# Overlapping 8x8 window extraction at stride 4 from a batched image

A Trainium2 kernel in Tile, and a series of changes to it. Each change is traced through the code, then its result is given.

The input is held in one SBUF tile `Lt`, with channel halves, batches and four 16-row bands spread over 128 lanes; batches 8–15 (`y` 1) are stored four floats later than batches 0–7, so one copy can read window j on some lanes and j - 1 or j + 1 on others. The first channels arrive by `nc.scalar` and `nc.sync` loads staged on lanes 32–95 of `GG`, and ScalarE and VectorE copy them into `Lt`; direct loads bring the remaining channels. Each `part` or `unit` then fills one of four `G` buffers in rotation, with `stream_shuffle` fetching the next band's rows for windows that cross a band. `part` buffers leave by an indexed scatter alone; a `unit` sends its middle 64 lanes (48 of them when the window crosses a band) by `nc.sync` and its outer lanes by a scatter whose index is beyond the bound on every lane to be dropped. Dependencies on `Lt` and `GG` are tracked from the accesses, while `free` removes the ordering between output stores because their rows are meant to be disjoint.

## The reference

~~~python
import numpy as np
def setup_inputs():
    batch, c, h, w = (16, 64, 64, 64)
    window_size = 8
    stride = 4
    return {'x': np.random.randn(batch, c, h, w).astype(np.float32), 'window_size': window_size, 'stride': stride}
def reference(x: np.ndarray, window_size: int, stride: int) -> np.ndarray:
    batch, c, h, w = x.shape
    n_h = (h - window_size) // stride + 1
    n_w = (w - window_size) // stride + 1
    result = np.zeros((batch, n_h, n_w, c, window_size, window_size), dtype=np.float32)
    for i in range(n_h):
        for j in range(n_w):
            h_start = i * stride
            w_start = j * stride
            result[:, i, j] = x[:, :, h_start:h_start + window_size, w_start:w_start + window_size].copy()
    return result
import numpy as _np_drawn
_drawn = setup_inputs
def setup_inputs():
    _np_drawn.random.seed(192896458)
    return _drawn()
~~~

## The kernel

This version passes the check below.

~~~python
from contextlib import ExitStack
import concourse.bass as bass
import concourse.tile as tile
from concourse import bass_utils, mybir
from concourse._compat import with_exitstack
@with_exitstack
def kernel_body(
    ctx: ExitStack,
    tc: tile.TileContext,
    x: bass.AP,
    window_size: int,
    stride: int,
    out: bass.AP,
):
    nc = tc.nc
    P = nc.NUM_PARTITIONS
    B, C, H, W = x.shape
    Bo, NH, NW, Co, WSo, WSo2 = out.shape
    WS = int(window_size)
    ST = int(stride)
    assert Bo == B and Co == C and WSo == WS and WSo2 == WS
    f32 = mybir.dt.float32
    i32 = mybir.dt.int32
    ALU = mybir.AluOpType
    CH = 2
    HQ = P // (B * CH)
    CL = C // CH
    RB = H // HQ
    NSLOT = RB // ST
    NWIN = NH * NW
    CFREE = C * WS * WS
    HP = P // CH
    YB = 8
    NY = B // YB
    QP = YB * HQ
    assert HQ == 4 and WS == 2 * ST and QP == 32 and NSLOT == 4
    lpool = ctx.enter_context(tc.tile_pool(name="lpool", bufs=1))
    ipool = ctx.enter_context(tc.tile_pool(name="ipool", bufs=1))
    gpool = ctx.enter_context(tc.tile_pool(name="gpool", bufs=1))
    PITCH = RB * W + W // 2
    Lt = lpool.tile([P, CL, PITCH], f32)
    L = [Lt[:, :, n * ST : n * ST + RB * W].rearrange("p c (r w) -> p c r w", r=RB) for n in range(2)]
    x_v = x.rearrange("(y b) (ch cl) (hq r) w -> ch y hq b cl (r w)", y=NY, ch=CH, hq=HQ)
    def lanes(ch, y):
        p0 = ch * HP + (NY - 1 - y) * QP
        return slice(p0, p0 + QP)
    SMALL, HWP, EVEN = 4, 6, 3
    def load(eng, ch, y, q, c0, c1):
        p0 = lanes(ch, y).start + q
        eng.dma_start(out=L[y][p0 : p0 + QP - HQ + 1 : HQ, c0:c1, :, :], in_=x_v[ch, y, q, :, c0:c1, :])
    def itile(name):
        return ipool.tile([P, 1], i32, name=name)
    FAR = float(2 * B * NWIN)
    names = ("pi", "tb", "tq", "th", "tg", "tm", "idx_y0", "idx_y1", "sw", "sw_lo", "sw_hi", "sx", "sx_lo", "sx_hi")
    pi, tb, tq, th, tg, tm, idx_y0, idx_y1, sw, sw_lo, sw_hi, sx, sx_lo, sx_hi = (itile(n) for n in names)
    nc.gpsimd.iota(pi[:, :], pattern=[[0, 1]], base=0, channel_multiplier=1)
    def bits(d, shift, mask):
        nc.vector.tensor_scalar(out=d[:, :], in0=pi[:, :], scalar1=shift, scalar2=mask, op0=ALU.logical_shift_right, op1=ALU.bitwise_and)
    def line(d, a, m, n=0):
        nc.vector.tensor_scalar(out=d[:, :], in0=a[:, :], scalar1=float(m), scalar2=float(n), op0=ALU.mult, op1=ALU.add)
    def tt(d, a, b, op=ALU.add):
        nc.vector.tensor_tensor(out=d[:, :], in0=a[:, :], in1=b[:, :], op=op)
    bits(tb, 2, YB - 1)
    bits(tq, 0, HQ - 1)
    bits(th, 6, 1)
    bits(tg, 5, 1)
    line(tb, tb, NWIN)
    line(tm, tq, NSLOT * NW)
    tt(tb, tb, tm)
    line(tm, th, NW)
    tt(tm, tm, tg)
    tt(idx_y0, tb, tm)
    line(idx_y1, idx_y0, 1, YB * NWIN)
    tt(tg, th, tg, ALU.subtract)
    tt(tg, tg, tg, ALU.mult)
    line(tm, th, 2 - YB * NWIN, YB * NWIN - 1)
    tt(sw, tb, tm)
    line(tg, tg, FAR)
    tt(sw, sw, tg)
    line(tm, th, FAR)
    tt(sw_lo, sw, tm)
    line(tm, th, -FAR, FAR)
    tt(sw_hi, sw, tm)
    nc.vector.tensor_scalar(out=tq[:, :], in0=tq[:, :], scalar1=float(HQ - 1), scalar2=FAR, op0=ALU.is_equal, op1=ALU.mult)
    tt(sx, sw, tq)
    tt(sx_lo, sw_lo, tq)
    tt(sx_hi, sw_hi, tq)
    NG = 4
    GF = C * WS * WS
    GG = gpool.tile([P, NG, GF], f32)
    G = [GG[:, n].rearrange("p (c r w) -> p c r w", c=C, r=WS) for n in range(NG)]
    TC = GF // (RB * W)
    FC = NG * TC // CH
    S = [GG[:, ch * NG // CH : (ch + 1) * NG // CH].rearrange("p n f -> p (n f)").rearrange("p (c r w) -> p c r w", c=FC, r=RB) for ch in range(CH)]
    x_b = x.rearrange("b (ch cl) (hq r) w -> ch hq b cl (r w)", ch=CH, hq=HQ)
    for q in range(HQ):
        for ch in range(CH):
            s = S[ch][QP + q : QP + q + (B - 1) * HQ + 1 : HQ]
            (nc.scalar, nc.sync)[ch].dma_start(out=s, in_=x_b[ch, q, :, 0:FC, :])
    for y in range(NY):
        for q in range(HQ):
            hw = y * HQ + q < HWP
            if hw:
                load(nc.sync, 0, y, q, FC + SMALL, CL)
            end = FC + SMALL if hw else CL
            if y * HQ + q == NY * HQ - 1:
                end -= EVEN + 1
            load(nc.gpsimd, 0, y, q, FC, end)
            load(nc.gpsimd, 1, y, q, FC, CL)
    load(nc.gpsimd, 0, NY - 1, HQ - 1, CL - EVEN - 1, CL - EVEN)
    load(nc.gpsimd, 0, NY - 1, HQ - 1, CL - EVEN, CL)
    PC = TC // 2
    first = [(0, ch, c) for ch in range(CH) for c in range(0, FC, PC)]
    then = [(1, ch, c) for ch in range(CH) for c in range(0, FC, PC)]
    for n, (y, ch, c) in enumerate(first + then):
        f = slice(QP + y * QP, QP + (y + 1) * QP)
        copy = nc.vector.tensor_copy if n % 3 else nc.scalar.copy
        tc.keep_in_program_order(copy(out=L[y][lanes(ch, y), c : c + PC, :, :], in_=S[ch][f, c : c + PC]))
    o_v = out.rearrange("b i j c r w -> (b i j) (c r w)")
    nxt = [min(p + 1, 31) for p in range(32)]
    def free(st):
        tc.declare_no_dep(st.ins, group="stores", reason="each store writes rows of its own")
        tc.add_to_no_dep_group("stores", st.ins)
    def scatter(g, ix, j, s):
        st = nc.gpsimd.indirect_dma_start(
            out=o_v,
            out_offset=bass.IndirectOffsetOnAxis(ap=ix[:, 0:1], axis=0),
            in_=g.rearrange("p c r w -> p (c r w)"),
            in_offset=None,
            element_offset=(s * NW + j) * CFREE,
            bounds_check=B * NWIN - 1,
            oob_is_err=False,
        )
        free(st)
    act, dve = nc.scalar.copy, nc.vector.tensor_copy
    def split(k):
        def both(out, in_):
            act(out=out[:, 0:k], in_=in_[:, 0:k])
            dve(out=out[:, k:], in_=in_[:, k:])
        return both
    EARLY = 3
    ACT_C = CL // 2
    at = 0
    def tile_():
        nonlocal at
        at += 1
        return G[(at - 1) % NG]
    def part(y, j):
        g = tile_()
        order = [(d, ch) for ch in range(CH) for d in range(P // QP)]
        for n, (d, ch) in enumerate(order):
            s, dj = d // NY, d % NY
            cols = slice((j + dj) * ST, (j + dj) * ST + WS)
            tc.keep_in_program_order(
                (act if n % 3 == 0 else dve)(
                    out=g[d * QP : (d + 1) * QP, ch * CL : (ch + 1) * CL, :, :],
                    in_=L[y][lanes(ch, y), :, s * ST : s * ST + WS, cols],
                )
            )
        scatter(g, (idx_y0, idx_y1)[y], j, 0)
    o_e = out.rearrange("b i j c r w -> j b i (c r w)")
    def unit(j, s):
        g = tile_()
        lo = j > (2 * EARLY if s < 2 else 0)
        hi = j < NW - 1
        cross = s == NSLOT - 1
        cols = slice(j * ST, j * ST + WS)
        for h in range(CH):
            a, b = (0 if lo else QP, HP) if h == 0 else (0, HP if hi else QP)
            d = slice(h * HP + a, h * HP + b)
            for n, ch in enumerate((h, 1 - h)):
                f = slice(ch * HP + a, ch * HP + b)
                cs = slice(ch * CL, (ch + 1) * CL)
                if cross:
                    act(out=g[d, cs, 0:ST, :], in_=L[h][f, :, s * ST : RB, cols])
                    nc.vector.stream_shuffle(out=g[d, cs, ST:WS, :], in_=L[h][f, :, 0:ST, cols], mask=nxt)
                else:
                    copy = (act, dve, dve, split(ACT_C))[h * CH + n]
                    copy(out=g[d, cs, :, :], in_=L[h][f, :, s * ST : s * ST + WS, cols])
        g_q = g.rearrange("p c r w -> p (c r w)")
        if cross:
            for q in range(HQ - 1):
                free(nc.sync.dma_start(out=o_e[j, :, s + q * NSLOT], in_=g_q[QP + q : QP + HP - HQ + 1 + q : HQ]))
        else:
            free(nc.sync.dma_start(out=o_e[j, :, s : s + (HQ - 1) * NSLOT + 1 : NSLOT], in_=g_q[QP : QP + HP]))
        outer = ((sw, sx), (sw_lo, sx_lo), (sw_hi, sx_hi))[0 if lo and hi else 1 if lo else 2]
        scatter(g, outer[cross], j, s)
    for n in range(EARLY):
        part(0, 2 * n)
    last = NW - 1
    js = [2, last, 0, *range(4, last, 2)]
    below = [(j, NSLOT - 2) for j in js]
    cross = [(j, NSLOT - 1) for j in js]
    js = list(range(2 * EARLY + 2, last, 2))
    plain = [(j, s) for j in js[:-1] for s in range(2)]
    plain += [(j, s) for s in range(2) for j in (last, 2 * EARLY, js[-1])]
    for n in range(EARLY):
        unit(*plain.pop(0))
        part(1, 2 * n)
    while cross:
        unit(*cross.pop(0))
        unit(*below.pop(0))
        if len(plain) > len(cross):
            unit(*plain.pop(0))
_INS = ['x', 'window_size', 'stride']
_OUTS = [((16, 15, 15, 64, 8, 8), 'float32')]
_NUMBERS = {'window_size': 8, 'stride': 4}
def kernel(**inputs):
    import numpy as _np
    import concourse.bacc as _bacc
    import concourse.tile as _tile
    from concourse import mybir as _mybir
    from concourse.bass_utils import run_bass_kernel_spmd as _run
    nc = _bacc.Bacc("TRN2", target_bir_lowering=False, num_devices=1)
    arrays, args = {}, []
    for name in _INS:
        if name in _NUMBERS:
            args.append(_NUMBERS[name])
            continue
        a = _np.ascontiguousarray(inputs[name])
        if a.dtype.kind in "iu":
            a = a.astype(_np.int64)
        arrays[f"in_{name}_dram"] = a
        args.append(nc.dram_tensor(f"in_{name}_dram", a.shape, _mybir.dt.from_np(a.dtype), kind="ExternalInput").ap())
    for i, (shape, dtype) in enumerate(_OUTS):
        dt = _mybir.dt.from_np(_np.dtype(dtype))
        args.append(nc.dram_tensor(f"out_{i}_dram", shape, dt, kind="ExternalOutput").ap())
    with _tile.TileContext(nc) as tc:
        kernel_body(tc, *args)
    r = _run(nc, [arrays], core_ids=[0])
    got = tuple(r.results[0][f"out_{i}_dram"] for i in range(len(_OUTS)))
    return got[0]
~~~

## The check

Each version is built for the chip and then run in the instruction-level simulator with its race detector on. The run must end, and the outputs must be finite and agree with the reference within bounds. A version can fail by a data race (a PSUM bank conflict among them), a semaphore race, a deadlock, NaN or inf, wrong values, a read of memory that it has not written, or a refusal by the build. The simulator fills memory that was never written with NaN and refuses most reads of bytes that still belong to an earlier tile. Tile gives a tile its slot at its first write; tiles of one tag take their slots in the order in which the code first writes them, while other ready work may be reordered; a deadlock over slots is found when the kernel is built.

## Change 1, to the kernel above

~~~diff
--- before.py
+++ after.py
@@ -44,7 +44,7 @@
     def lanes(ch, y):
         p0 = ch * HP + (NY - 1 - y) * QP
         return slice(p0, p0 + QP)
-    SMALL, HWP, EVEN = 4, 6, 3
+    SMALL, HWP = 4, 6
     def load(eng, ch, y, q, c0, c1):
         p0 = lanes(ch, y).start + q
         eng.dma_start(out=L[y][p0 : p0 + QP - HQ + 1 : HQ, c0:c1, :, :], in_=x_v[ch, y, q, :, c0:c1, :])
@@ -74,48 +74,48 @@
     tt(tg, th, tg, ALU.subtract)
     tt(tg, tg, tg, ALU.mult)
     line(tm, th, 2 - YB * NWIN, YB * NWIN - 1)
-    tt(sw, tb, tm)
-    line(tg, tg, FAR)
-    tt(sw, sw, tg)
-    line(tm, th, FAR)
-    tt(sw_lo, sw, tm)
-    line(tm, th, -FAR, FAR)
+    tt(tm, tb, tm)
+    line(sw, tg, FAR)
+    tt(sw, sw, tm)
+    line(sx, th, 2 * YB * NWIN - 2, 1 - YB * NWIN)
+    tt(sx, sx, tg, ALU.mult)
+    tt(sx, sx, tm)
+    nc.vector.tensor_scalar(out=tq[:, :], in0=tq[:, :], scalar1=float(HQ - 1), scalar2=FAR, op0=ALU.is_equal, op1=ALU.mult)
+    tt(sx, sx, tq)
+    line(tm, tg, -FAR, FAR)
+    tt(tq, tm, th, ALU.mult)
+    tt(tm, tm, tq, ALU.subtract)
     tt(sw_hi, sw, tm)
-    nc.vector.tensor_scalar(out=tq[:, :], in0=tq[:, :], scalar1=float(HQ - 1), scalar2=FAR, op0=ALU.is_equal, op1=ALU.mult)
-    tt(sx, sw, tq)
-    tt(sx_lo, sw_lo, tq)
-    tt(sx_hi, sw_hi, tq)
+    tt(sx_hi, sx, tm)
+    tt(sw_lo, sw, tq)
+    tt(sx_lo, sx, tq)
     NG = 4
     GF = C * WS * WS
     GG = gpool.tile([P, NG, GF], f32)
     G = [GG[:, n].rearrange("p (c r w) -> p c r w", c=C, r=WS) for n in range(NG)]
     TC = GF // (RB * W)
-    FC = NG * TC // CH
-    S = [GG[:, ch * NG // CH : (ch + 1) * NG // CH].rearrange("p n f -> p (n f)").rearrange("p (c r w) -> p c r w", c=FC, r=RB) for ch in range(CH)]
+    FC = (NG * TC // CH, NG * TC // CH - 1)
+    S = [GG[:, ch * NG // CH : (ch + 1) * NG // CH].rearrange("p n f -> p (n f)").rearrange("p (c r w) -> p c r w", c=NG * TC // CH, r=RB) for ch in range(CH)]
     x_b = x.rearrange("b (ch cl) (hq r) w -> ch hq b cl (r w)", ch=CH, hq=HQ)
     for q in range(HQ):
         for ch in range(CH):
-            s = S[ch][QP + q : QP + q + (B - 1) * HQ + 1 : HQ]
-            (nc.scalar, nc.sync)[ch].dma_start(out=s, in_=x_b[ch, q, :, 0:FC, :])
+            s = S[ch][QP + q : QP + q + (B - 1) * HQ + 1 : HQ, 0 : FC[ch]]
+            (nc.scalar, nc.sync)[ch].dma_start(out=s, in_=x_b[ch, q, :, 0 : FC[ch], :])
     for y in range(NY):
         for q in range(HQ):
             hw = y * HQ + q < HWP
             if hw:
-                load(nc.sync, 0, y, q, FC + SMALL, CL)
-            end = FC + SMALL if hw else CL
-            if y * HQ + q == NY * HQ - 1:
-                end -= EVEN + 1
-            load(nc.gpsimd, 0, y, q, FC, end)
-            load(nc.gpsimd, 1, y, q, FC, CL)
-    load(nc.gpsimd, 0, NY - 1, HQ - 1, CL - EVEN - 1, CL - EVEN)
-    load(nc.gpsimd, 0, NY - 1, HQ - 1, CL - EVEN, CL)
+                load(nc.sync, 0, y, q, FC[0] + SMALL, CL)
+            load(nc.gpsimd, 0, y, q, FC[0], FC[0] + SMALL if hw else CL)
+            load(nc.gpsimd, 1, y, q, FC[1], CL)
     PC = TC // 2
-    first = [(0, ch, c) for ch in range(CH) for c in range(0, FC, PC)]
-    then = [(1, ch, c) for ch in range(CH) for c in range(0, FC, PC)]
+    first = [(0, ch, c) for ch in range(CH) for c in range(0, FC[ch], PC)]
+    then = [(1, ch, c) for ch in range(CH) for c in range(0, FC[ch], PC)]
     for n, (y, ch, c) in enumerate(first + then):
         f = slice(QP + y * QP, QP + (y + 1) * QP)
+        e = min(c + PC, FC[ch])
         copy = nc.vector.tensor_copy if n % 3 else nc.scalar.copy
-        tc.keep_in_program_order(copy(out=L[y][lanes(ch, y), c : c + PC, :, :], in_=S[ch][f, c : c + PC]))
+        tc.keep_in_program_order(copy(out=L[y][lanes(ch, y), c:e, :, :], in_=S[ch][f, c:e]))
     o_v = out.rearrange("b i j c r w -> (b i j) (c r w)")
     nxt = [min(p + 1, 31) for p in range(32)]
     def free(st):
@@ -178,10 +178,7 @@
                     copy = (act, dve, dve, split(ACT_C))[h * CH + n]
                     copy(out=g[d, cs, :, :], in_=L[h][f, :, s * ST : s * ST + WS, cols])
         g_q = g.rearrange("p c r w -> p (c r w)")
-        if cross:
-            for q in range(HQ - 1):
-                free(nc.sync.dma_start(out=o_e[j, :, s + q * NSLOT], in_=g_q[QP + q : QP + HP - HQ + 1 + q : HQ]))
-        else:
+        if not cross:
             free(nc.sync.dma_start(out=o_e[j, :, s : s + (HQ - 1) * NSLOT + 1 : NSLOT], in_=g_q[QP : QP + HP]))
         outer = ((sw, sx), (sw_lo, sx_lo), (sw_hi, sx_hi))[0 if lo and hi else 1 if lo else 2]
         scatter(g, outer[cross], j, s)
~~~

The change removes the `nc.sync` stores of cross units, recomputes `sw`, `sx` and their variants so the scatter covers those rows, shortens `S[1]` staging to seven channels and merges the split loads. Two things are to be checked: whether `sx`, `sx_lo` and `sx_hi` give every valid lane its own output row, and whether staged copies and loads together fill all channels of `L`.

`line(sx, th, 2 * YB * NWIN - 2, 1 - YB * NWIN)` gives -1799 for `th` 0 and 1799 for `th` 1. It is multiplied by `tg`, which is 1 on lanes 32–95 only, and added to `tm`. So `sx` is `tb` on lanes 32–63, `tb` + 1800 on 64–95, `tb` + 1799 on 0–31 and `tb` + 1 on 96–127: window j for both `y`, then j - 1 for `y` 1 and j + 1 for `y` 0. With j even, each row has one writer. Lanes with q 3 gain 7200, past the bound 3599. `tq` then holds 7200 on lanes 96–127 and `tm` on lanes 0–31, so, beyond what `sx` drops, `sx_lo` and `sx_hi` drop only the unwritten quarter.

`FC` is (8, 7). Half 0 copies channels 0–7 and loads 8–31. Half 1 copies 0–6, since `e = min(c + PC, FC[ch])` ends at 7, and loads 7–31. The unstaged last 1024 floats of `G[3]` are written by `unit(8, 0)`, which has `lo` and `hi` true, before its scatter reads them.

Verdict: it passes the check.

Result: the version passed the check.

## Change 2, to the kernel above

~~~diff
--- before.py
+++ after.py
@@ -44,7 +44,7 @@
     def lanes(ch, y):
         p0 = ch * HP + (NY - 1 - y) * QP
         return slice(p0, p0 + QP)
-    SMALL, HWP, EVEN = 4, 6, 3
+    SMALL, HWP = 4, 6
     def load(eng, ch, y, q, c0, c1):
         p0 = lanes(ch, y).start + q
         eng.dma_start(out=L[y][p0 : p0 + QP - HQ + 1 : HQ, c0:c1, :, :], in_=x_v[ch, y, q, :, c0:c1, :])
@@ -102,13 +102,8 @@
             hw = y * HQ + q < HWP
             if hw:
                 load(nc.sync, 0, y, q, FC + SMALL, CL)
-            end = FC + SMALL if hw else CL
-            if y * HQ + q == NY * HQ - 1:
-                end -= EVEN + 1
-            load(nc.gpsimd, 0, y, q, FC, end)
+            load(nc.gpsimd, 0, y, q, FC, FC + SMALL if hw else CL)
             load(nc.gpsimd, 1, y, q, FC, CL)
-    load(nc.gpsimd, 0, NY - 1, HQ - 1, CL - EVEN - 1, CL - EVEN)
-    load(nc.gpsimd, 0, NY - 1, HQ - 1, CL - EVEN, CL)
     PC = TC // 2
     first = [(0, ch, c) for ch in range(CH) for c in range(0, FC, PC)]
     then = [(1, ch, c) for ch in range(CH) for c in range(0, FC, PC)]
~~~

The change deletes `EVEN` and the two extra `nc.gpsimd` loads, so that channel half 0 of the last `y` and `q` is loaded from `FC` in one call. Two things are to be checked: whether that call's range ends at `CL` for the last `y` and `q`, and whether every read of those lanes through `L` is ordered after the merged load.

For `y` 1 and `q` 3, `y * HQ + q` is 7. `HWP` is 6, so `hw` is false, no `nc.sync` load is issued, and `FC + SMALL if hw else CL` is 32. The one `nc.gpsimd` call covers channels 8–31. The staged copies step through `range(0, FC, PC)`, that is 0, 2, 4 and 6, two channels each, and fill 0–7. All 32 channels are written, each once.

The merged load writes lanes 3, 7, ..., 31 through `L[1]`. `part(0, 2 * n)` reads only lanes 32–63 and 96–127. The first reader of lanes 0–31 is `unit(8, 0)`: `lo` is true, so `f` is 0 to 64, and it reads through `L[0]`. Both views are slices of the single tile `Lt`, so their bytes overlap and the read, later in the code, is made to wait for the load. `free` lifts ordering only among output stores. The Trainium skill, "DMA: Bandwidth & Descriptors", states that the full semaphore increment means the data has landed. Later readers depend on the same load.

Verdict: it passes the check.

Result: the version passed the check.

## Change 3, on top of change 1

~~~diff
--- before.py
+++ after.py
@@ -178,7 +178,10 @@
                     copy = (act, dve, dve, split(ACT_C))[h * CH + n]
                     copy(out=g[d, cs, :, :], in_=L[h][f, :, s * ST : s * ST + WS, cols])
         g_q = g.rearrange("p c r w -> p (c r w)")
-        if not cross:
+        if cross:
+            for q in range(HQ - 1):
+                free(nc.sync.dma_start(out=o_e[j, :, s + q * NSLOT], in_=g_q[QP + q : QP + HP - HQ + 1 + q : HQ]))
+        else:
             free(nc.sync.dma_start(out=o_e[j, :, s : s + (HQ - 1) * NSLOT + 1 : NSLOT], in_=g_q[QP : QP + HP]))
         outer = ((sw, sx), (sw_lo, sx_lo), (sw_hi, sx_hi))[0 if lo and hi else 1 if lo else 2]
         scatter(g, outer[cross], j, s)
~~~

The change restores, for cross units, three `nc.sync` stores of the middle lanes to `o_e`, beside the scatter through `sx`, `sx_lo` or `sx_hi`. Two things are to be checked: whether the rows these stores write are disjoint from the scatter's, as `free` declares, and whether each slice of `g_q` holds the lanes that belong to its output rows.

The first cross unit is `unit(2, 3)`. `lo` and `hi` are both true, so its scatter uses `sx`. In the version it starts from, `sx` is no longer beyond the bound on the middle lanes: it is `tb` on lanes 32–63 and `tb` + 1800 on 64–95, with 7200 added only where q is 3. Lane 32 has b 0 and q 0, so its index is 0, and the offset `(s * NW + j)` is 47: output row 47. The restored store for `q` 0 sends lane 32 to `o_e[2, :, 3]`, batch 0, which is row 3 * 15 + 2 = 47 as well. All 48 rows of the three stores are also scattered.

`free` puts both in the group "stores", so no edge joins them. One runs on the `nc.sync` queue, the other on the `nc.gpsimd` queue, and the Trainium skill, "DMA: Bandwidth & Descriptors", leaves a waited semaphore as the only order between DMAs. The two writes race.

The slices are right: lanes 32 + q in steps of 4 are batches 0 to 15. Both writers carry identical bytes, so either order leaves the same values; the race rule is what breaks.

Verdict: it fails with a data race.

Result: the version failed with a data race.

~~~text
RaceCondition: Single-core race (core 0)
WRITE(out_0_dram) without proper synchronization with prior op WRITE(out_0_dram) that updates DMAHW1_49 to 48, but this WRITE only waited on DMAHW1_49 >= 32. Both are SDMA packets (numbered per (queue, engine) ring, over the whole run, in the order their producers registered them): prior is packets on HWDGE queue of SP (qSPDynamicHW) engines 0,1,2,3,4,5,6,7,8,9,10,11,12,13,14,15 (#13 on engine 0); current is packet #25 on SWDGE queue 0 (qPoolDynamic) engine 0: different DMA queues, and nothing but a waited semaphore orders packets across queues. Remedy: wait the earlier DMA's semaphore before  [cut]
[cut]
~~~

## Change 4, on top of change 2

~~~diff
--- before.py
+++ after.py
@@ -182,20 +182,17 @@
         scatter(g, outer[cross], j, s)
     for n in range(EARLY):
         part(0, 2 * n)
-    last = NW - 1
-    js = [2, last, 0, *range(4, last, 2)]
-    below = [(j, NSLOT - 2) for j in js]
-    cross = [(j, NSLOT - 1) for j in js]
-    js = list(range(2 * EARLY + 2, last, 2))
-    plain = [(j, s) for j in js[:-1] for s in range(2)]
-    plain += [(j, s) for s in range(2) for j in (last, 2 * EARLY, js[-1])]
+    js = list(range(2, NW - 1, 2))
+    plain = [(j, s) for j in (NW - 1, 2 * EARLY, *range(2 * EARLY + 2, NW - 1, 2)) for s in range(2)]
+    below = [(j, NSLOT - 2) for j in (0, NW - 1, *js)]
+    cross = [(j, NSLOT - 1) for j in (NW - 1, 0, *js)]
     for n in range(EARLY):
         unit(*plain.pop(0))
         part(1, 2 * n)
-    while cross:
+    while below:
         unit(*cross.pop(0))
         unit(*below.pop(0))
-        if len(plain) > len(cross):
+        if plain:
             unit(*plain.pop(0))
 _INS = ['x', 'window_size', 'stride']
 _OUTS = [((16, 15, 15, 64, 8, 8), 'float32')]
~~~

The change reorders the `plain`, `below` and `cross` lists, starting `plain` and `cross` at the last column, and alters the loop conditions to `while below` and `if plain`. Two things are to be checked: whether every lane of each `G` buffer has been written before `scatter` first reads it, and whether the lists issue each needed `(j, s)` pair exactly once.

The staging loads write lanes 32–95 of all four `G` buffers and no others. The three `part(0, 2 * n)` calls take `G[0]`, `G[1]` and `G[2]` and write all 128 lanes of each. The fourth tile, `G[3]`, goes to the first `plain` entry, now (14, 0). There `lo` is 14 > 6, true, but `hi` is 14 < 14, false. For `h` 1 the slice is `(0, HP if hi else QP)`, so `d` is 64 to 96, and the unit writes lanes 0–95. Lanes 96–127 of `G[3]` have never been written.

`scatter(g, outer[cross], j, s)` passes the whole of `g` as `in_`, so it reads those 32 lanes. Any later write to them must wait for this read. The index `sw_lo` carries `FAR` there, so on a chip the rows would be discarded; the simulator still refuses the read.

The lists themselves are complete: 10 `plain`, 8 `below` and 8 `cross` pairs, each once. Three `plain` entries go early and seven in the first seven of eight passes.

Verdict: it reads memory that it has not written, or goes out of bounds.

Result: the version read memory that it had not written, or went out of bounds.

~~~text
RuntimeError: Attempt to read data for sbuf tensor GG_105 (id: 21) accessed memory that's partially uninitialized
~~~

## Change 5, on top of change 2

~~~diff
--- before.py
+++ after.py
@@ -192,10 +192,10 @@
     for n in range(EARLY):
         unit(*plain.pop(0))
         part(1, 2 * n)
-    while cross:
+    while below:
         unit(*cross.pop(0))
         unit(*below.pop(0))
-        if len(plain) > len(cross):
+        if plain:
             unit(*plain.pop(0))
 _INS = ['x', 'window_size', 'stride']
 _OUTS = [((16, 15, 15, 64, 8, 8), 'float32')]
~~~

The change runs the final loop while `below` is non-empty and issues a `plain` unit in each pass as long as any remain. Two things are to be checked: whether `cross`, `below` and `plain` are all fully consumed without a pop from an empty list, and whether under the shifted `G` rotation every lane `scatter` reads has been written.

`plain` has 10 entries: four from `js[:-1]` and six from the second line. The `EARLY` loop pops three, leaving seven. `cross` and `below` hold eight each and lose one each per pass, so `while below` runs eight passes and `cross` is never popped empty. `if plain` pops in passes 1 to 7 and is false in pass 8. All 26 pairs are issued once.

The order of tiles changes only from the twelfth on; the loop begins at the tenth, on `G[1]`. Before it, `part(0, 0)`, `part(0, 2)` and `part(0, 4)` write every lane of `G[0]`, `G[1]` and `G[2]`, and `unit(8, 0)`, with 8 > 6 and 8 < 14, writes every lane of `G[3]`. So whichever buffer a later unit takes, an outer quarter it skips holds old data of the same tile `GG`. Units with j 14 use `sw_lo` or `sx_lo`, and units with j 0, or j 6 below slot 2, use `sw_hi` or `sx_hi`; the skipped quarter's index is at least 7200 against 3599, so nothing stale is stored. Each refill of `GG` still waits for the earlier stores' reads, because `free` covers only store against store.

Verdict: it passes the check.

Result: the version passed the check.
